# A change to a kernel

A Trainium2 kernel in Tile. Each change is traced through the code before it is run; then its result is given, and at the end why.

## The inputs

From the reference program:

~~~python
D_MODEL = 1024
BATCH = 1
SEQ = 512
DEPTH = 2
CHUNK = 64
N_META = 16
N_HEADS_A = 8
HEAD_DIM = 64
D_A = N_HEADS_A * HEAD_DIM
N_IDX_HEADS = 8
IDX_DIM = HEAD_DIM
TOPK_MAX = 256
POOL_WINDOWS = (2, 4, 8, 16)
N_POOL_GROUPS = len(POOL_WINDOWS)
D_B = D_MODEL // 2
POOL_GROUP_DIM = D_B // N_POOL_GROUPS
Q_BLOCK = 128
ROPE_THETA = 10000.0
EPS = 1e-6
NEG_INF = -1e30
IN_WIDTHS = (D_A, HEAD_DIM, HEAD_DIM, D_A, D_B, D_B, N_IDX_HEADS * IDX_DIM, IDX_DIM, N_IDX_HEADS, 2 * D_MODEL)
D_IN = sum(IN_WIDTHS)
kernel_name = 'hybrid_dsa_pool_gated_block'
_drawn_inputs = setup_inputs
def setup_inputs(seed: int = 0) -> dict:
    key = jax.random.key(seed)
    ks = jax.random.split(key, 12)
    def nrm(k, shape, scale):
        return scale * jax.random.normal(k, shape, jnp.float32)
    return {
        'x': nrm(ks[0], (BATCH, SEQ, D_MODEL), 1.0),
        'meta_tokens': nrm(ks[1], (N_META, D_MODEL), 1.0),
        'norm_gain': 1.0 + nrm(ks[2], (DEPTH, D_MODEL), 0.05),
        'w_in': nrm(ks[3], (DEPTH, D_MODEL, D_IN), D_MODEL ** -0.5),
        'q_norm_gain': 1.0 + nrm(ks[4], (DEPTH, HEAD_DIM), 0.05),
        'k_norm_gain': 1.0 + nrm(ks[5], (DEPTH, HEAD_DIM), 0.05),
        'pool_w': nrm(ks[6], (DEPTH, N_POOL_GROUPS, POOL_GROUP_DIM, POOL_GROUP_DIM), POOL_GROUP_DIM ** -0.5),
        'pool_b': nrm(ks[7], (DEPTH, D_B), 0.02),
        'pool_scale': 1.0 + nrm(ks[8], (DEPTH, D_B), 0.1),
        'w_branch_a': nrm(ks[9], (DEPTH, D_A, D_MODEL), D_A ** -0.5),
        'w_branch_b': nrm(ks[10], (DEPTH, D_B, D_MODEL), D_B ** -0.5),
        'w_out': nrm(ks[11], (DEPTH, D_MODEL, D_MODEL), D_MODEL ** -0.5),
    }
def setup_inputs(seed=0):
    import zlib
    import numpy as np
    out = dict(_drawn_inputs(seed))
    spreads = {}
    factors = {'q_norm_gain': 8.0, 'k_norm_gain': 8.0, 'pool_b': 6.016}
    for name, (base, spread) in spreads.items():
        noise = np.random.default_rng([zlib.crc32(name.encode()), seed]).standard_normal(out[name].shape)
        drawn = base * np.exp(spread * noise) if base else spread * noise
        out[name] = jnp.asarray(drawn.astype(out[name].dtype))
    for name, factor in factors.items():
        out[name] = (out[name] * factor).astype(out[name].dtype)
    return out
~~~

## The kernel

This version passes the check below. Parts that the changes do not touch are left out, as marked.

~~~python
from collections import deque
from contextlib import ExitStack, nullcontext
import concourse.bass as bass
import concourse.tile as tile
from concourse import mybir
from concourse._compat import with_exitstack
F32 = mybir.dt.float32
F32R = mybir.dt.float32r
AF = mybir.ActivationFunctionType
OP = mybir.AluOpType
AX = mybir.AxisListType
D = 1024
KT = D // 128
T = 528
NM = 16
NH = 8
HD = 64
EPS = 1e-6
BIG = 1e30
TAKEN = -3e38
IDX_SCALE = (NH ** -0.5) * (HD ** -0.5)
TOK = [(0, 16), (16, 128), (144, 128), (272, 128), (400, 128)]
HB = 272
NCOL = 968
LB = 6
# ... lines 26 to 35 left out
R_IDX = 3
UF = 2
QI = 3
LEAD = 5
NK = [144, 272, 400, 528]
KPARTS = [[(0, 144)], [(0, 272)], [(0, 400)], [(0, 272), (272, 256)]]
KV = 200
class Metered:
    def __init__(self, engine, cost):
        self.engine, self.cost, self.us = engine, cost, 0.0
    def __getattr__(self, name):
        fn = getattr(self.engine, name)
        def call(*a, **k):
# ... lines 49 to 54 stand in the diff
        n *= d
    return n
def pe_cost(name, out, a, b):
    if name == "transpose":
        return 0.082 if a.dtype == F32R else 0.107
    n = cols(b)
    if a.dtype == F32R:
        return max(n / 2167, 0.107)
    return 4 * n / 2400 / (2 if out.shape[0] <= 64 else 1)
def dve_cost(name, out, a=None, *rest):
    if name == "memset":
        return 0.1
    n = max(cols(out), cols(a))
    return 0.15 + n * (0.00052 if name in ("tensor_copy", "tensor_scalar") else 0.00104)
# ... lines 69 to 75 stand in the diff
    tmp = ctx.enter_context(tc.tile_pool(name="tmp", bufs=2))
    psum = ctx.enter_context(tc.tile_pool(name="psum", bufs=4, space=bass.MemoryType.PSUM))
    ctx.enter_context(tc.manual_schedule(engines={mybir.EngineType.PE, mybir.EngineType.DVE}))
    def f(ap):
        return ap.bitcast(F32)
    BANKS = {"d": 3, "a": 4, "v": 1}
    def bank(tag, dt=F32):
        return psum.tile([128, 512], dt, tag=tag, name=tag, bufs=BANKS[tag])
    def w_rows(w, c0, cols):
        return w.rearrange("(k p) e -> p k e", p=128)[:, :, c0:c0 + cols]
    chunks = []
    mixed, by_dma, plain, keep = set(), set(), set(), set()
    metas = {7: 0, 10: 1}
    for l in range(2):
        wi = w_rows(w_in[l], 0, w_in.shape[2])
        keep |= {len(chunks), len(chunks) + 2}
        chunks.append([(wi[:, :, 2176:2432], 0)])
        plain.add(len(chunks))
        chunks.append([(wi[:, :, 512:640], 0), (wi[:, :, 2688:2816], 128)])
# ... lines 95 to 105 left out
    def w_place():
        c = W["load"]
        W["load"] += 1
        kt = chunks[c][0][0].shape[1]
        raws[c] = [wpool.tile([128, kt // 2, 2048 // kt], F32, tag="raw", name="raw", bufs=4) for s in range(2)]
        return c
    def w_fetch(c, s):
        kt = chunks[c][0][0].shape[1]
        for src, o in chunks[c]:
            nc.sync.dma_start(raws[c][s][:, :, o:o + src.shape[2]], src[:, s * kt // 2:(s + 1) * kt // 2, :])
# ... lines 116 to 128 left out
        return wpool.tile([128, 1024], F32R, tag="w", name="w", bufs=8)
    def w_prep_enqueue(casts_first=False, after=None):
# ... lines 131 to 134 left out
        kt = chunks[c][0][0].shape[1]
        cols = 2048 // kt
# ... lines 137 to 142 left out
        parts = ready[c] = ([], [])
        def split(which):
            t = w_tile().rearrange("p (k e) -> p k e", e=cols)
            parts[which].extend(t[:, k] for k in range(kt // 2))
            return t
        his = {}
        def high(s):
            his[s] = split(0)
            act.copy(his[s], raws[c][s])
        def low(s):
            dve.tensor_sub(split(1), raws[c][s], f(his[s]))
# ... lines 154 to 156 left out
        def second():
            low(0)
            high(1)
        def minus(s):
            t = split(1)
            act.activation(t, raws[c][s], AF.Copy, scale=-1.0)
            gp.dma_start(t, raws[c][s], accum_op=OP.add)
        def plus(s):
            t = split(0)
            act.copy(t, raws[c][s])
# ... lines 167 to 169 left out
        def highs():
            with tc.issue_after(after[0]) if after else nullcontext():
# ... lines 172 to 175 left out
        elif c in by_dma:
            prep_q.extend((lambda: minus(0), lambda: minus(1), lambda: plus(0)))
            if c in metas:
                prep_q.append(lambda: meta_queries(metas[c], raws[c]))
            prep_q.append(lambda: plus(1))
        else:
            prep_q.extend((lambda: high(0), second, lambda: low(1)))
    def mixed_prep(c):
# ... lines 184 to 187 left out
        def hi(n):
            t = w_tile().rearrange("p (s k e) -> p s k e", s=2, k=4)
            ops[n] = t
            act.copy(t[:, 0], blk[src[n]])
        def lo(n):
            dve.tensor_sub(ops[n][:, 1], blk[src[n]], f(ops[n][:, 0]))
        def mix(eng, to, x, y, op):
            eng.tensor_tensor(blk[to], blk[x], blk[y], op=op)
# ... lines 196 to 201 left out
        def i2():
# ... lines 203 to 206 left out
            mix(dve, "a21", "a21", "a22", OP.add)
# ... lines 208 to 226 left out
        def counted(fn):
            def item():
                fn()
# ... lines 230 to 232 left out
        return [counted(fn) for fn in (i0, i1, i2, i3, i4, i5, i6, i7, i8)]
# ... lines 234 to 236 left out
    def chunk(ahead=True):
# ... lines 238 to 240 left out
        if ahead:
            w_prep_enqueue()
# ... lines 243 to 247 left out
    def later(fn, n=2):
        pend.append((count[0] + n, fn))
# ... lines 250 to 265 left out
    def group_done():
        count[0] += 1
        due = [p for p in pend if p[0] <= count[0]]
        for p in due:
            pend.remove(p)
        for p in due:
            p[1]()
        if prep_q and hold[0]:
            hold[0] -= 1
            prep_one()
        half_done()
        spare[0] += FULL * (pe.us - seen[0]) - (dve.us - seen[1])
        spare[0] = min(spare[0], CAP)
        seen[0], seen[1] = pe.us, dve.us
        while spare[0] > 0 and sel:
            before = dve.us
            try:
                next(sel[0])
            except StopIteration:
                sel.popleft()
            spare[0] -= dve.us - before
        seen[1] = dve.us
# ... lines 288 to 295 left out
    start = one.tile([128, 2, D], F32, tag="D", name="start")
    junk, mt = start[:, 0, :], start[:16, 1, :]
    dma = nc.sync.dma_start
    xt = one.tile([128, 4, D], F32, tag="C", name="xt")
    dma(consts[:, :128], c_tab[:, :128])
    dma(xt[:, 0, :D // 2], x[0, 0:128, :D // 2])
# ... lines 302 to 315 left out
        ps = bank("d")
# ... lines 317 to 322 left out
    dma(xt[:, 0, D // 2:], x[0, 0:128, D // 2:])
# ... lines 324 to 331 left out
    ident = consts[:, 0:128]
# ... lines 333 to 339 left out
    act.copy(identr, ident)
    mhalf = one.tile([128, 1], F32, name="mhalf")
    dve.memset(mhalf, -0.5)
    parT = one.tile([128, 32], F32, name="parT")
    rowed = one.tile([128, 6, 5], F32, name="rowed")
    rk0, rstd, ss0, e0, hr, ir = (rowed[:, i] for i in range(6))
    fold = one.tile([128, 32], F32, name="fold")
    psc = one.tile([128, 8], F32, name="psc")
    RES = [one.tile([128, KT, T], F32, tag="R", name="res")]
    dram = ctx.enter_context(tc.tile_pool(name="dram", bufs=1, space=bass.MemoryType.DRAM))
    KK = one.tile([128, 2, T], F32R, name="KK")
# ... lines 351 to 362 left out
        return tmp.tile([128, n], F32, tag=f"sm{n}", name=name, bufs=6)
    def sheet(n, name):
        if n > HB:
            return tmp.tile([128, 544], F32, tag="L", name=name, bufs=LB)
        return tmp.tile([128, HB], F32, tag="tt", name=name, bufs=6)
    def tables(l, keys):
        if keys:
            gk = tmp.tile([128, 64], F32, tag="gk", name="gk", bufs=1)
            gp.tensor_scalar(gk, gains[:, 1, l], -0.125, None, op0=OP.mult)
# ... lines 372 to 377 left out
        gp.tensor_tensor(Cg, ctab, bc(g), op=OP.mult)
        gp.tensor_tensor(Sg.rearrange("p t (a d) -> p t a d", a=2), s4, sw(g), op=OP.mult)
    def inv_rms(o, i, eng=gp):
        half = mhalf[:o.shape[0], :1].to_broadcast(list(o.shape))
        if i is not None:
            eng.tensor_scalar(o, i, EPS, None, op0=OP.add)
        return gp.tensor_tensor(o, o, half, op=OP.pow).ins
    hhi = one.tile([128, KT, T], F32R, name="hhi")
    hlo = one.tile([128, KT, T], F32R, name="hlo")
    H = hhi, hlo
    NF = [None]
    NM = []
    def norm_cols(l, rstd, tiles):
        a, b = TOK[tiles[0]][0], sum(TOK[tiles[-1]])
        rb = bank("a")
        for t in tiles:
            s, m = TOK[t]
            pe.transpose(rb[:, s - a:s - a + m], rstd[:m, t:t + 1].to_broadcast([m, 128]), ident[:m, :m])
        if a == 0:
            NF[0] = [one.tile([128, 4, T], F32, tag=tag, name="nf") for tag in ("Ahi", "Alo")]
        def column(k):
# ... lines 399 to 407 stand in the diff
                column(k)
                end = act.copy(hhi[:, k, a:a + n], nf[k])
            if k >= lag:
                j = k - lag
                (gp if j in pool else dve).tensor_sub(hlo[:, j, a:a + n], nf[j], f(hhi[:, j, a:a + n]))
        return end.ins
    def by_columns(ps, n, passes):
        for p, (h, w) in enumerate(passes):
            for k in range(KT):
# ... lines 417 to 430 stand in the diff
        dst = qm[:, 4 * g:4 * g + 4, :]
        later(lambda: meta_sum(ps, 256, lambda total: q_post(0, total, True, dst, g)), 1)
    def tok_group(t, w):
        e = 256
        s, m = TOK[t]
        ps = bank("d")
        for h in H:
            for k in range(KT):
                pe.matmul(ps[:m, :e], h[:, k, s:s + m], w[0][k][:, :e], start=k == 0 and h is hhi, stop=False)
                if h is hlo and k == 3:
                    half_done()
        for k in range(KT):
            pe.matmul(ps[:m, :e], hhi[:, k, s:s + m], w[1][k][:, :e], start=False, stop=k == KT - 1)
        return ps
    def plain_mm(ps, t, k, raw):
        s, m = TOK[t]
        pe.matmul(ps[:m, :KV], NF[0][k // 4][:, k % 4, s:s + m], raw[k // 4][:, k % 4, :KV], start=k == 0,
                  stop=k == KT - 1)
    def plain_trio(raw, mid):
        pss = [bank("v"), bank("d"), bank("d")]
        for k in range(KT):
# ... lines 452 to 454 left out
        by_columns(pss[0], KV, [(lambda k: NF[0][k // 4][:, k % 4, 0:32], lambda k: raw[k // 4][:, k % 4, :KV])])
        return pss
    def plain_group(t, raw):
        ps = bank("d")
        for k in range(KT):
# ... lines 460 to 463 left out
    def dense(w, mt_, a, n, rhs=H, kt=KT, late=False):
        ps = bank("d")
        c = slice(mt_ * 128, (mt_ + 1) * 128)
        steps = [(w[0], r, k) for k in range(kt) for r in rhs] + [(w[1], rhs[0], k) for k in range(kt)]
        if late:
            steps.sort(key=lambda e: e[2] == kt - 1 if late == "k" else e[1] is rhs[1])
        parts = max(n * kt // 1024, 1)
        for e, (ww, r, k) in enumerate(steps):
            pe.matmul(ps[:, :n], ww[k][:, c], r[:, k, a:a + n], start=e == 0, stop=e == len(steps) - 1)
            if (e + 1) % (len(steps) // parts) == 0 and e + 1 < len(steps):
                (group_done if (e + 1) * 4 // len(steps) == 2 and parts == 4 else half_done)()
        return ps
# ... lines 476 to 485 stand in the diff
            act.activation(ss[:m], ss[:m], AF.Relu, bias=e0[:m, t:t + 1])
            gp.tensor_tensor(rk0[:m, t:t + 1], ss[:m], mhalf[:m], op=OP.pow)
            half, raised, plain_ = hr[:m, t:t + 1], ir[:m, t:t + 1], rstd[:m, t:t + 1]
        else:
# ... lines 490 to 497 stand in the diff
            dve.tensor_tensor(t2[:m, 64 * g:64 * g + 64].rearrange("p (a d) -> p a d", a=2),
                              p2[:, g].rearrange("p (a d) -> p a d", a=2)[:, ::-1, :],
                              S[:m, t].rearrange("p (a d) -> p a d", a=2), op=OP.mult)
        if t:
# ... lines 502 to 508 stand in the diff
        else:
            act.activation(VM, ps[:m, 64:128], AF.Copy, scale=half)
            def meta_values():
                rp = bank("a")
                pe.matmul(rp[:, :64], repl, VM, start=True, stop=True)
                for h in range(NH):
                    dve.tensor_scalar(BV[:, h // 2, h % 2, :], rp[:, :64], hmask[:, h:h + 1], None, op0=OP.mult)
            later(meta_values, 3)
        gp.tensor_tensor(t1[:m, :128], t1[:m, :128], t2[:m, :128], op=OP.add)
        ks = tmp.tile([128, 4, 128], F32R, tag="P", name="ks", bufs=PB)
        k4 = ks[:m].rearrange("p (g a) (b d) -> p g a b d", g=2, b=2)
        b1 = v1[:, :, None, :].to_broadcast([m, 2, 2, 64])
        def second():
            if l == 0:
                dve.tensor_tensor(v1, v1, rowed[:m, 0:2, t:t + 1].to_broadcast([m, 2, 64]), op=OP.mult)
            else:
                dve.tensor_scalar(t1[:m, :64], t1[:m, :64], rk[:m], None, op0=OP.mult)
            act.copy(k4[:, :, 0], b1)
        def third():
            dve.tensor_sub(k4[:, :, 1], b1, f(k4[:, :, 0]))
        def trans():
            tp = bank("a", F32R)
            for j in range(4):
                pe.transpose(tp[:, j * 128:j * 128 + m], ks[:m, j, :], identr[:m, :m])
# ... lines 533 to 541 stand in the diff
        t1 = tmp.tile([128, HB], F32, tag="tt", name="t1", bufs=6)
        t2 = tmp.tile([128, HB], F32, tag="tt", name="t2", bufs=6)
        v1 = t1[:m, :256].rearrange("p (h d) -> p h d", h=4)
        C, S = (Cg[:m, t], Sg[:m, t]) if normed else (ctab[:m, t], stab[:m, t])
        dve.tensor_tensor(v1, p3, C[:, None, :].to_broadcast([m, 4, 64]), op=OP.mult)
        dve.tensor_tensor(t2[:m, :256].rearrange("p (h a d) -> p h a d", h=4, a=2), swapped(ps[:m, :256], 4),
                          S.rearrange("p (a d) -> p a d", a=2)[:, None, :, :].to_broadcast([m, 4, 2, 32]), op=OP.mult)
        if normed:
            sq = tmp.tile([128, HB], F32, tag="tt", name="sq", bufs=6)
            act.activation(sq[:m, :256], ps[:m, :256], AF.Square, scale=HD ** -0.5)
            ss = small(4, "ss4")
            rq = small(4, "rq")
        def norms():
            dve.tensor_reduce(ss[:m], sq[:m, :256].rearrange("p (h d) -> p h d", h=4), axis=AX.X, op=OP.add)
            inv_rms(rq[:m] if t == 0 else RQ[:, t - 1, 4 * g:4 * g + 4], ss[:m], dve)
        if normed and t == 0:
            norms()
        gp.tensor_tensor(t1[:m, :256], t1[:m, :256], t2[:m, :256], op=OP.add)
# ... lines 560 to 563 left out
        def second():
            if normed and t == 0:
                dve.tensor_tensor(v1, v1, rq[:m, :, None].to_broadcast([m, 4, 64]), op=OP.mult)
            act.copy(qs[:m, :, 0:64], v1)
            if normed and t:
                norms()
        def third():
            dve.tensor_sub(qs[:m, :, 64:128], v1, f(qs[:m, :, 0:64]))
        def trans():
            tp = bank("a", F32R)
            for h in range(4):
                pe.transpose(tp[:, h * 128:h * 128 + m], qs[:m, h, :], identr[:m, :m])
            act.copy(dst, f(tp).rearrange("p (h c) -> p h c", h=4)[:, :, :m])
        later(second, 1)
        later(third, QN if normed else QI)
        later(trans, QN + 1 if normed else QI + 1)
    SC = {}
    def index_steps(i, g, qS):
        n = NK[i]
        for hh in range(4):
            h = 4 * g + hh
            r = tmp.tile([128, 544], F32, tag="L", name="r", bufs=LB)
            for o, w in KPARTS[i]:
# ... lines 587 to 590 left out
                act.activation(r[:, o:o + e], ps[:, :e], AF.Relu, scale=wab[:, i - 1, h:h + 1])
            later(lambda h=h, r=r: accumulate(i, h, r), 1)
            yield
    def accumulate(i, h, r):
        n = NK[i]
        if h == 0:
            SC[i] = tmp.tile([128, n], F32, tag=f"sc{i}", name=f"sc{i}", bufs=1)
            dve.tensor_scalar(SC[i], r[:, :n], wsg[:, i - 1, 0:1], 0.0, op0=OP.mult, op1=OP.add)
        else:
            dve.scalar_tensor_tensor(SC[i], r[:, :n], wsg[:, i - 1, h:h + 1], SC[i], op0=OP.mult, op1=OP.add)
        if h == NH - 1:
            dve.memset(SC[i][0:64, n - 64:n], -BIG)
            if i % 2:
                sel.append(topk_steps([i - 1, i]))
    X0 = {name: one.tile([128, n], F32, name=f"late_{name}") for name, n in (("w", NH), ("abs", 4), ("sign", 4))}
    def late_weights():
        wp = bank("a")
        w4 = X0["w"].rearrange("p (g a b) -> p a g b", g=2, a=2)
        for a in range(2):
            pe.matmul(wp[64 * a:64 * a + 64, :4].rearrange("p (g b) -> p g b", g=2), ident[:, 64:128], w4[:, a],
                      start=True, stop=True)
        act.activation(X0["abs"], wp[:, :4], AF.Abs, scale=IDX_SCALE)
        act.activation(X0["sign"], wp[:, :4], AF.Sign, scale=-1.0)
    def late_queries(g, raw, now):
        ps = bank("d")
        for k in range(KT):
            for a in range(2):
                pe.matmul(ps[64 * a:64 * a + 64, :128], NF[0][k // 4][:, k % 4, 80:144],
                          raw[k // 4][:, k % 4, 128 * a:128 * a + 128], start=k == 0, stop=k == KT - 1,
                          skip_group_check=True)
        def post():
            p3 = ps[:, :128].rearrange("p (h d) -> p h d", h=2)
            t1 = tmp.tile([128, HB], F32, tag="tt", name="t1", bufs=6)
            t2 = tmp.tile([128, HB], F32, tag="tt", name="t2", bufs=6)
            v1 = t1[:, :128].rearrange("p (h d) -> p h d", h=2)
            dve.tensor_tensor(v1, p3, ctab0[:, None, :].to_broadcast([128, 2, 64]), op=OP.mult)
            dve.tensor_tensor(t2[:, :128].rearrange("p (h a d) -> p h a d", h=2, a=2), swapped(ps[:, :128], 2),
                              stab0.rearrange("p (a d) -> p a d", a=2)[:, None, :, :].to_broadcast([128, 2, 2, 32]),
                              op=OP.mult)
            gp.tensor_tensor(t1[:, :128], t1[:, :128], t2[:, :128], op=OP.add)
            qs = tmp.tile([128, 2, 128], F32R, tag="P", name="qs", bufs=PB)
            dst = tmp.tile([128, 2, 128], F32R, tag="B", name="q0", bufs=8)
            def trans():
                tp = bank("a", F32R)
                for b in range(2):
                    pe.transpose(tp[:, b * 128:b * 128 + 128], qs[:, b, :], identr)
                act.copy(dst, f(tp)[:, :256].rearrange("p (h c) -> p h c", h=2))
            later(lambda: act.copy(qs[:, :, 0:64], v1), 1)
            later(lambda: dve.tensor_sub(qs[:, :, 64:128], v1, f(qs[:, :, 0:64])), QI)
            later(trans, QI + 1)
            later(lambda: fill.append(late_scores(g, dst)), FI - 1)
        if now:
            post()
        else:
            later(post, 1)
    def late_scores(g, q):
        n = NK[0]
        for b in range(2):
# ... lines 649 to 653 left out
            act.activation(r[:, n - 1::-1], ps[:, :n], AF.Relu, scale=X0["abs"][:, e:e + 1])
            later(lambda e=e, r=r: late_sum(e, r), 1)
            yield
    def late_sum(e, r):
        n = NK[0]
        if e == 0:
            SC[0] = tmp.tile([128, n], F32, tag="sc0", name="sc0", bufs=1)
            dve.tensor_scalar(SC[0], r[:, :n], X0["sign"][:, 0:1], 0.0, op0=OP.mult, op1=OP.add)
        else:
            dve.scalar_tensor_tensor(SC[0], r[:, :n], X0["sign"][:, e:e + 1], SC[0], op0=OP.mult, op1=OP.add)
        if e == 3:
            later(late_fold, 1)
    def late_fold():
        n = NK[0]
        ps = bank("a")
        for a in range(2):
            pe.matmul(ps[64:128, :n], ident[:, 64 * a:64 * a + 64], SC[0], start=a == 0, stop=a == 1)
# ... lines 671 to 673 left out
    def topk_steps(tiles):
        for rnd in range(16):
            now = [i for i in tiles if i or rnd < 2]
# ... lines 677 to 684 left out
        for i in tiles:
            dve.tensor_scalar(SC[i], SC[i], TAKEN, BIG, op0=OP.not_equal if i else OP.is_equal, op1=OP.mult)
# ... lines 687 to 692 left out
    def attention(ensure):
        st, pvs, pms, turned = {}, {}, {}, []
        def logits(u):
            i, j = divmod(u, 4)
            if j == 0:
                ensure(i)
                pms[i] = tmp.tile([128, NH, 16], F32, tag="pm", name="pm")
                dve.tensor_scalar(NR[:, i], RQ[:, i], -1.0, None, op0=OP.mult)
            st[u] = []
            for hh in range(2):
                h = 2 * j + hh
                qS = QS[i, h // 4][:, h % 4, :]
                for pi, (o, w) in enumerate(KPARTS[i]):
# ... lines 706 to 709 left out
        def soft(u):
# ... lines 711 to 713 left out
            L = {}
            for hh, pi, o, w, ps in st[u]:
# ... lines 716 to 718 left out
                dve.tensor_tensor_reduce(L[hh][:, o:o + e], ps[:, :e], SC[i][:, n - 1::-1] if i == 0 else SC[i][:, o:o + e], 1.0,
                                         3e38 if pi == 0 else mn[:, hh:hh + 1], op0=OP.add, op1=OP.min,
                                         accum_out=mn[:, hh:hh + 1])
            dve.tensor_tensor(mn, mn, RQ[:, i, 2 * j:2 * j + 2], op=OP.mult)
            for hh in range(2):
                h = 2 * j + hh
                act.activation(L[hh][:, :n], L[hh][:, :n], AF.Exp, scale=NR[:, i, h:h + 1], bias=mn[:, hh:hh + 1],
                               accum_out=sm[:, hh:hh + 1])
            st[u] = L, sm
        def scale(u):
# ... lines 729 to 737 left out
        def turn(u):
            i = u // 4
            L = st[u]
            pts = []
            for b0 in range(1, i + 2, 2):
                bs = [b for b in (b0, b0 + 1) if b <= i + 1]
                tp = bank("a")
# ... lines 745 to 761 left out
        def meta_turn(i):
            tp = bank("a")
# ... lines 764 to 776 left out
        for u in range(-1, 17):
# ... lines 778 to 784 left out
            if u >= 1:
                turned.append(u - 1)
                if u % 4 == 0 or (u > 8 and u % 2 == 0):
                    while turned:
                        values(turned.pop(0))
# ... lines 790 to 799 left out
    def meta_attn(qm):
        ps = bank("a")
# ... lines 802 to 807 left out
        dve.tensor_reduce(mn, ps[:, :16], axis=AX.X, op=OP.min)
        act.activation(lt[:, :16], ps[:, :16], AF.Exp, scale=-1.0, bias=mn, accum_out=sm)
# ... lines 810 to 812 left out
        dve.tensor_scalar(lt[:, :16], lt[:, :16], rs, None, op0=OP.mult)
        yield
        tp = bank("a")
        pe.transpose(tp[:16, :128], lt[:, :16], ident)
        pt = tmp.tile([128, 4, 2, 16], F32, tag="P", name="pt", bufs=PB)
        act.copy(pt[:16], tp[:16, :128].rearrange("p (a b c) -> p a b c", a=4, b=2))
# ... lines 819 to 824 left out
        dve.tensor_tensor(dst, pv[:, :64].rearrange("p (a c) -> p a c", a=4), dst, op=OP.mult)
        split_q.append((0, 16))
        yield
    def sums_of_h(l, s0, n2):
        ts_ = one.tile([128, 2, 2, 4, T // 2], F32R, tag="R", name="hsum")
        c0, c1 = slice(s0, s0 + n2), slice(s0 + n2, s0 + 2 * n2)
        far = dram.tile([128, 2, 2, 2, n2], F32, name=f"far{l}")
        nf = NF[0]
        t1_ = []
        def sums(g):
            k = slice(2 * g, 2 * g + 2)
# ... lines 836 to 840 left out
            act.copy(ts_[:, 1, 0, k, :n2], a1)
            act.copy(ts_[:, 0, 0, k, :n2], b1)
        def lows(g):
            k = slice(2 * g, 2 * g + 2)
# ... lines 845 to 850 left out
        def fetch(w, g):
            if (w, g) == (0, 1):
                back[w, g] = [(slice(k, k + 1), sheet(n2, "hsheet")[:, None, :n2]) for k in (2, 3)]
            else:
                t = tmp.tile([128, T], F32, tag="B", name="hsheet", bufs=8) if w == 0 else sheet(T, "hsheet")
                back[w, g] = [(slice(2 * g, 2 * g + 2), t[:, :2 * n2].rearrange("p (k c) -> p k c", k=2))]
            for k, t in back[w, g]:
                dma(t, far[:, w, g, k.start - 2 * g:k.stop - 2 * g])
        def high(w, g):
            if w == 0 and not t1_:
                t1_.append(one.tile([128, 2, 4, T // 2], F32R, tag="Alo", name="hsum1"))
            for k, t in back[w, g]:
                act.copy(H[0][:, k, c1] if w else t1_[0][:, 0, k, :n2], t)
# ... lines 864 to 885 left out
    ROLES = [(0, 1, 2), (2, 0, 1), (1, 2, 0)]
    NEEDS = {"a11": 1, "a12": 2, "s2": 4, "s1": 5, "s3": 6, "s4": 7, "a22": 8}
    def mix_gates(zb, ta, s0, n2, operands, splits, alos):
        base = popped[0] - progress[W["use"]]
        for q in range(8):
# ... lines 891 to 893 left out
            w_prep_enqueue()
            bs = [bank("d") for _ in range(3)]
            U, S, X = (bs[r] for r in ROLES[q % 3])
            done = [0]
            def product(ps, name, start):
                while progress[c] <= NEEDS[name]:
                    prep_one()
                B, wt = operands[name], ops[name]
                for k in range(4):
                    for e, (x, y) in enumerate(((0, 0), (0, 1), (1, 0))):
                        pe.matmul(ps[:, :n2], wt[:, x, k], B(y, k), start=start and k == e == 0,
                                  stop=k == 3 and e == 2, skip_group_check=True)
            def end():
                done[0] += 1
                group_done()
                while prep_q and (popped[0] < base + 9 * q + LEAD + done[0] * 9 // 7 or (q == 7 and done[0] > 4)):
                    prep_one()
            def gate(eh, t, src, in_sheet):
                j = 2 * q + eh
                cs = slice(s0 + t * n2, s0 + (t + 1) * n2)
                if q < 4:
                    th = src if in_sheet else sheet(n2, "th")[:, :n2]
                    act.activation(th, src, AF.Tanh, scale=0.5)
                    d = zb[:, j, cs]
                    later(lambda: dve.scalar_tensor_tensor(d, th, 1.0, d, op0=OP.add, op1=OP.mult), 2)
                else:
                    act.activation(ta[j - KT][:, cs], src, AF.Tanh, scale=0.5)
            def total(eh, t, ps, part):
                o = sheet(n2, "c")[:, :n2]
                dve.tensor_tensor(o, ps[:, :n2], part, op=OP.add)
                gate(eh, t, o, True)
            def out(ps, name):
                o = sheet(n2, name)[:, :n2]
                act.copy(o, ps[:, :n2])
                return o
            if q >= 4:
                for j in (2 * q - KT, 2 * q + 1 - KT):
                    ta[j] = tmp.tile([128, T], F32, tag="B", name="ta", bufs=8)
# ... lines 932 to 934 left out
            product(X, "a12", True)
# ... lines 936 to 938 left out
            total(0, 0, X, p1)
# ... lines 940 to 942 left out
            end()
            if q == 7:
                alos()
            product(U, "s3", False)
            total(1, 1, U, p5)
            end()
            product(S, "s4", False)
            end()
            product(U, "a22", False)
            total(0, 1, S, u)
            gate(1, 0, U[:, :n2], False)
            end()
# ... lines 955 to 964 stand in the diff
            tp = bank("v" if t == 0 else "a")
# ... lines 966 to 987 stand in the diff
            dve.tensor_tensor(w, w, parT[:, 4 * s + k:4 * s + k + 2, None].to_broadcast([128, 2, KV]), op=OP.mult)
    def x_mm(ps, t, ks):
        s, m = TOK[t]
        for k in ks:
# ... lines 992 to 1021 stand in the diff
        x_mm(ps2, 2, range(2))
        column = norm_cols(0, rstd, (2,))
# ... lines 1024 to 1059 stand in the diff
    room = [None]
    for l in range(2):
        full = [(0, 0, HB, 0), (1, HB, T - HB, 0)]
        halves = full if l == 0 else [(1, 16, T - 16, 0)]
        KI[0] = one.tile([128, 2, T], F32R, tag="C", name="KI")
        kept = dram.tile([128, KT, T], F32, name="kept0") if l == 0 else rows_kept
        def turn_rows(k):
            t = room[0][:, k % 4]
            dve.transpose(t, RES[0][:, k, 16:])
            rows_ = rows_kept.rearrange("(b i) f -> i b f", i=32)
            def leave():
                for a in range(4):
                    dma(rows_[:, :, k * 128 + 32 * a:k * 128 + 32 * a + 32],
                        t[32 * a:32 * a + 32].rearrange("p (b j) -> p b j", j=32))
            later(leave, 1)
        rate[0] = R_IDX
        def index_queries(t, g, w):
            qi = tmp.tile([128, 4, 128], F32R, tag="B", name="qi", bufs=8)
            ps = tok_group(t, w)
            later(lambda: q_post(t, ps, False, qi), 1)
            later(lambda: fill.append(index_steps(t - 1, g, qi)), FI)
# ... lines 1081 to 1084 left out
        else:
            pss = plain_trio(raws[kv], hooks[0])
            w = chunk()
            W["use"] += 1
            for t in (1, 2):
                later(lambda t=t, ps=pss[t]: kv_post(l, t, ps), 1)
            later(lambda ps=pss[0]: meta_sum(ps, KV, lambda total: kv_post(l, 0, total)), 1)
            group_done()
        turns = deque(range(4, KT))
        def late_chunk(g, c, now=False):
            late_queries(g, raws.pop(c), now)
            w_load()
        if l == 0:
# ... lines 1098 to 1108 stand in the diff
            halved = hooks[1]()
            group_done()
            order = ("q", 2), ("k", 3), ("k", 4), ("q", 3), ("q", 4)
        for what, t in order:
            if what == "k":
                ps = plain_group(t, raws[kv])
                later(lambda t=t, ps=ps: kv_post(l, t, ps), 1)
            else:
                index_queries(t, 0, w)
# ... lines 1118 to 1123 stand in the diff
                w_prep_enqueue(True, (halved,))
        w = chunk()
        for t in range(1, 5):
            if t == 1:
                late_chunk(1, early_raw + 2)
            else:
                index_queries(t, 1, w)
            for k in (2 * t - 2, 2 * t - 1) if l == 0 else ():
                dma(kept[:, k, :], RES[0][:, k, :])
            group_done()
        s0, n2 = (0, T // 2) if l == 0 else (16, (T - 16) // 2)
        early, late, last_sum, operands = sums_of_h(l, s0, n2)
        def queries(g):
            w = chunk()
            for t in range(1, 5):
                dst = QS[t - 1, g] = tmp.tile([128, 4, 128], F32R, tag="B", name="qq", bufs=8)
                ps = tok_group(t, w)
                later(lambda t=t, ps=ps, dst=dst: q_post(t, ps, True, dst, g), 1)
                group_done()
        tables(l, False)
        sb = one.tile([128, 4, T], F32, tag="D", name="silb")
        for c in range(2):
            w = chunk()
            for mi in range(2):
                j = 2 * c + mi
                for hf, a, n, o in halves:
                    ps = dense(w, mi, a, n)
                    th = sheet(n, "th")
                    act.activation(th[:, :n], ps[:, :n], AF.Tanh, scale=0.5)
                    later(lambda th=th, ps=ps, j=j, a=a, n=n: dve.scalar_tensor_tensor(
                        sb[:, j, a:a + n], th[:, :n], 1.0, ps[:, :n], op0=OP.add, op1=OP.mult), 1)
                    group_done()
                    if hf and early:
                        early.popleft()()
        pw = tmp.tile([128, 4, 128], F32, tag="B", name="pw", bufs=8)
        nc.sync.dma_start(pw, pool_w[l].rearrange("g c d -> c g d"))
        mhi = one.tile([128, 4, T], F32R, tag="Ahi", name="mhi")
        mlo = one.tile([128, 4, T], F32R, tag="Alo", name="mlo")
        def finish(j, u, cur):
            dve.scalar_tensor_tensor(cur[:, 16:544], cur[:, 16:544], 1.0 / (2 << j), u[:, 16:544], op0=OP.mult,
                                     op1=OP.subtract)
        def mix(j, u, pj, l=l, pw=pw, sb=sb, mhi=mhi, mlo=mlo, halves=halves):
            b = parT[:, 16 + 4 * l + j:17 + 4 * l + j]
            s = psc[:, 4 * l + j:4 * l + j + 1]
            pss = []
            for hf, a, n, o in halves:
                ps = bank("a")
                pe.matmul(ps[:, :n], pw[:, j, :], pj[:, 16 + a:16 + a + n], start=True, stop=True)
                pss.append(ps)
            def second():
                for (hf, a, n, o), ps in zip(halves, pss):
                    d = sb[:, j, a:a + n]
                    dve.scalar_tensor_tensor(d, ps[:, :n], b, d, op0=OP.add, op1=OP.mult)
                    act.activation(mhi[:, j, a:a + n], d, AF.Copy, scale=s)
            def third():
                for hf, a, n, o in halves:
                    dve.scalar_tensor_tensor(mlo[:, j, a:a + n], sb[:, j, a:a + n], s, f(mhi[:, j, a:a + n]),
                                             op0=OP.mult, op1=OP.subtract)
            later(second, 1)
            later(third, 2)
        drain()
        for c in (1, 0):
            w = chunk()
            for mi in (1, 0):
                j = 2 * c + mi
                u = tmp.tile([128, 544], F32, tag="L", name="u", bufs=LB)
                gp.memset(u[:, 0:16], 0.0)
                for hf, a, n, o in full:
                    ps = dense(w, mi, a, n)
                    act.copy(u[:, 16 + a:16 + a + n], ps[:, :n])
                    group_done()
                cur, other = u, None
                for e in range(j + 1):
# ... lines 1197 to 1199 left out
                    gp.tensor_tensor(nxt[:, lo_:544], cur[:, lo_:544], cur[:, lo_ - d:544 - d], op=OP.add)
                    other = cur if cur is not u else None
                    cur = nxt
                gp.tensor_tensor(cur[:, 16:32], cur[:, 16:32], rect[:, j, :], op=OP.mult)
                later(lambda j=j, u=u, cur=cur: finish(j, u, cur), UF + j // 2)
                later(lambda j=j, u=u, cur=cur: mix(j, u, cur), UF + 1 + j // 2)
        zb = one.tile([128, KT, T], F32, tag="C", name="zb")
        ta = {}
        queries(0)
        sa = one.tile([128, 4, T], F32, tag="D", name="sila")
        SIL["a"] = sa
        for c in range(2):
            w = chunk()
            for mi in range(2):
                j = 2 * c + mi
                for hf, a, n, o in halves:
                    ps = dense(w, mi, a, n)
                    th = sheet(n, "th")
                    act.activation(th[:, :n], ps[:, :n], AF.Tanh, scale=0.5)
                    later(lambda th=th, ps=ps, j=j, a=a, n=n: dve.scalar_tensor_tensor(
                        sa[:, j, a:a + n], th[:, :n], 1.0, ps[:, :n], op0=OP.add, op1=OP.mult), 1)
                    group_done()
# ... lines 1222 to 1232 left out
        fill.append(attend())
# ... lines 1234 to 1237 left out
        for c in range(2):
# ... lines 1239 to 1241 left out
            for mi in range(4):
                j = 4 * c + mi
                for hf, a, n, o in halves:
                    ps = dense(w, mi, a, n, (mhi, mlo), 4)
                    act.copy(zb[:, j, a:a + n], ps[:, :n])
                    if late and (l == 1 or hf):
                        late.popleft()()
                    group_done() if hf else half_done()
        hold[0] = 10 ** 6
        last_sum()
        ahi = one.tile([128, 4, T], F32R, tag="Ahi", name="ahi")
        alo = one.tile([128, 4, T], F32R, tag="Alo", name="alo")
        alo_q = []
        def splits():
            while split_q:
                a, n = split_q.pop(0)
                act.copy(ahi[:, :, a:a + n], sa[:, :, a:a + n])
                alo_q.append((a, n))
# ... lines 1260 to 1268 left out
        for c in range(2):
            w = chunk()
            for mi in range(4):
                j = 4 * c + mi
                for hf, a, n, o in (halves if l == 0 else [(0, 16, HB - 16, 0), (1, HB, T - HB, 0)]):
                    ps = dense(w, mi, a, n, (ahi, alo), 4, True)
                    d = ta[j][:, a:a + n]
                    dve.scalar_tensor_tensor(d, d, 1.0, ps[:, :n], op0=OP.add, op1=OP.mult)
                    dve.tensor_add(d, d, zb[:, j, a:a + n])
                    act.copy(hhi[:, j, a:a + n], d)
                    if j < KT - 1:
                        pool_end = gp.tensor_sub(hlo[:, j, a:a + n], d, f(hhi[:, j, a:a + n]))
                    else:
                        dve.tensor_sub(hlo[:, j, a:a + n], d, f(hhi[:, j, a:a + n]))
                    if hf:
                        group_done()
                if c == 0:
                    if mi == 0:
                        RES[0] = one.tile([128, KT, T] if l == 0 else [128, 4, D], F32, tag="R", name="res")
# ... lines 1288 to 1292 left out
        if l == 0:
            with tc.issue_after(pool_end.ins):
                tables(1, True)
            sq = tmp.tile([128, 544], F32, tag="L", name="sqs", bufs=LB)
# ... lines 1297 to 1306 left out
                        t = tmp.tile([128, HB], F32, tag="tt", name="tq", bufs=6)
# ... lines 1308 to 1310 left out
                        t = last[hf] = tmp.tile([128, HB], F32, tag="tt", name="tl", bufs=6)
# ... lines 1312 to 1325 left out
            room[0] = one.tile([128, 4, 512], F32, tag="D", name="turned")
# ... lines 1327 to 1357 left out
                    ot = tmp.tile([128, HB], F32, tag="tt", name="ot", bufs=6)
# ... lines 1359 to 1362 left out
_OUT = (1, 512, 1024)
# ... lines 1364 to 1386 left out
def kernel(**inputs):
# ... lines 1388 to 1396 left out
    for name, a in given:
        arrays[f"in_{name}_dram"] = a
        args.append(nc.dram_tensor(f"in_{name}_dram", a.shape, mybir.dt.from_np(a.dtype), kind="ExternalInput").ap())
    args.append(nc.dram_tensor("out_0_dram", _OUT, F32, kind="ExternalOutput").ap())
# ... lines 1401 to 1404 left out
~~~

## The check

Each version is built for the chip and then run in the instruction-level simulator with its race detector on. The run must end, and the outputs must be finite and agree with the reference within bounds. A version can fail by a data race, a semaphore race, a deadlock, NaN or inf, wrong values, a read of memory that it has not written, or a refusal by the build. The simulator fills memory that was never written with NaN and refuses most reads of bytes that still belong to an earlier tile. Tile gives a tile its slot at its first write; tiles of one tag take their slots in the order in which the code first writes them, while other ready work may be reordered; a deadlock over slots is found when the kernel is built.

## Change 1, to the kernel above

~~~diff
--- before.py
+++ after.py
@@ -49,6 +49,15 @@
             self.us += self.cost(name, *a)
             return fn(*a, **k)
         return call
+class Ordered:
+    def __init__(self, engine, pin):
+        self.engine, self.pin, self.pinned = engine, pin, False
+    def __getattr__(self, name):
+        fn = getattr(self.engine, name)
+        def call(*a, **k):
+            made = fn(*a, **k)
+            return self.pin(made) if self.pinned else made
+        return call
 def cols(ap):
     n = 1
     for d in ap.shape[1:]:
@@ -69,7 +78,7 @@
 @with_exitstack
 def tile_block(ctx: ExitStack, tc: tile.TileContext, x, meta, w_in, pool_w, w_a, w_b, w_out, rows, hgain, c_tab, out):
     nc = tc.nc
-    act, gp = nc.scalar, nc.gpsimd
+    act, gp = (Ordered(engine, tc.keep_in_program_order) for engine in (nc.scalar, nc.gpsimd))
     pe, dve = Metered(nc.tensor, pe_cost), Metered(nc.vector, dve_cost)
     one = ctx.enter_context(tc.tile_pool(name="one", bufs=1))
     wpool = ctx.enter_context(tc.tile_pool(name="wpool", bufs=2))
@@ -399,9 +408,9 @@
             dve.scalar_tensor_tensor(NF[0][k // 4][:, k % 4, a:b], RES[0][:, k, a:b],
                                      parT[:, l * 8 + k:l * 8 + k + 1], rb[:, :b - a], op0=OP.mult, op1=OP.mult)
         return column
-    def norm_half(l, hf, rstd, lag=1, pool=(1, 3, 5, 7), done=False):
+    def norm_half(l, hf, rstd, lag=1, pool=(1, 3, 5, 7)):
         a, n = (0, HB) if hf == 0 else (HB, T - HB)
-        column = (lambda k: None) if done else norm_cols(l, rstd, (0, 1, 2) if hf == 0 else (3, 4))
+        column = norm_cols(l, rstd, (0, 1, 2) if hf == 0 else (3, 4))
         nf = [NF[0][k // 4][:, k % 4, a:a + n] for k in range(KT)]
         for k in range(KT + lag):
             if k < KT:
@@ -417,14 +426,14 @@
                 j = slice(32 * (k % 4), 32 * (k % 4) + 32)
                 pe.matmul(ps[j, :n], h(k), w(k), start=p == 0 and k < 4, stop=p == len(passes) - 1 and k >= 4,
                           skip_group_check=True)
-    def meta_sum(ps, n, then, lag=1):
+    def meta_sum(ps, n, then):
         part = tmp.tile([128, HB], F32, tag="tt", name="part", bufs=6)
         act.copy(part[:, :n], ps[:, :n])
         def add():
             total = bank("a")
             pe.matmul(total[:16, :n], fold[:, :16], part[:, :n], start=True, stop=True)
             then(total)
-        later(add, lag)
+        later(add, 1)
     def meta_queries(g, raw):
         ps = bank("d")
         by_columns(ps, 256, [(lambda k: NM[k // 4][:, k % 4, :], lambda k: raw[k // 4][:, k % 4, :])])
@@ -476,10 +485,15 @@
     def swapped(ap, h):
         return ap.rearrange("p (h a d) -> p h a d", h=h, a=2)[:, :, ::-1, :]
     turned = [None]
-    def kv_post(l, t, ps):
+    def kv_post(l, t, ps, lag=0):
         s, m = TOK[t]
         p2 = ps[:m, :256].rearrange("p (g c) -> p g c", g=2)[:, :, 0:64]
-        sq = tmp.tile([128, 64], F32, tag="tt", name="sq", bufs=6)
+        if l == 0:
+            room_ = tmp.tile([128, T], F32, tag="B", name="kt", bufs=8)
+            t1, t2, sq = room_[:, :128], room_[:, 128:256], room_[:, 256:320]
+        else:
+            sq = tmp.tile([128, 64], F32, tag="tt", name="sq", bufs=6)
+            t1, t2 = (tmp.tile([128, HB], F32, tag="tt", name=name, bufs=6) for name in ("t1", "t2"))
         ss = small(1, "ss")
         act.activation(sq[:m], ps[:m, 0:64], AF.Square, scale=HD ** -0.5, accum_out=ss[:m])
         if l == 0:
@@ -490,8 +504,6 @@
             rk = small(1, "rk")
             inv_rms(rk[:m], ss[:m])
             half, raised, plain_ = 0.5, IDX_SCALE, 1.0
-        t1 = tmp.tile([128, HB], F32, tag="tt", name="t1", bufs=6)
-        t2 = tmp.tile([128, HB], F32, tag="tt", name="t2", bufs=6)
         v1 = t1[:m, :128].rearrange("p (g d) -> p g d", g=2)
         for g, (C, S) in enumerate(((Cg, Sg), (ctab, stab))):
             dve.tensor_tensor(v1[:, g], p2[:, g], C[:m, t], op=OP.mult)
@@ -502,7 +514,7 @@
             act.activation(V[:, t - 1, :], ps[:, 64:128], AF.Copy, scale=half)
             if t == 1:
                 act.activation(X0["w"], ps[:, 192:200], AF.Copy, scale=plain_)
-                later(late_weights, 2 if l == 0 else 1)
+                later(late_weights, 1)
             else:
                 act.activation(wab[:, t - 2], ps[:, 192:200], AF.Abs, scale=raised)
                 act.activation(wsg[:, t - 2], ps[:, 192:200], AF.Sign)
@@ -533,9 +545,9 @@
             t4 = f(tp).rearrange("p (g j c) -> p g j c", g=2, j=2)
             act.copy(KK[:, :, s:s + m], t4[:, 0, :, :m])
             turned[0] = act.copy(KI[0][:, :, s:s + m], t4[:, 1, :, :m]).ins
-        later(second, 1)
-        later(third, 2)
-        later(trans, 4 if t else 3)
+        later(second, 1 + lag)
+        later(third, 2 + lag)
+        later(trans, 4 + lag)
     def q_post(t, ps, normed, dst, g=0):
         s, m = TOK[t]
         p3 = ps[:m, :256].rearrange("p (h d) -> p h d", h=4)
@@ -955,10 +967,9 @@
             splits()
             ready.pop(c)
     dve.memset(ss0, 1.0)
-    copied, squared = {}, {}
     def x_rows(t):
         return mt if t == 0 else xt[:, t - 1, :]
-    def x_turn(t, parts=(0, 4), on_act=(4,), behind=None):
+    def x_turn(t, parts=(0, 4), on_act=(4,)):
         s, m = TOK[t]
         kk = KT if t == 0 else 4
         for k0 in parts:
@@ -966,22 +977,29 @@
             for k in range(kk):
                 c = (k0 + k) * 128
                 pe.transpose(tp[:, k * m:(k + 1) * m], x_rows(t)[:, c:c + 128], ident[:m, :m])
-            with tc.issue_after(behind) if behind else nullcontext():
-                copied[t] = (act.copy if k0 in on_act else dve.tensor_copy)(
-                    RES[0][:, k0:k0 + kk, s:s + m], tp[:, :kk * m].rearrange("p (k c) -> p k c", k=kk)).ins
+            (act.copy if k0 in on_act else dve.tensor_copy)(
+                RES[0][:, k0:k0 + kk, s:s + m], tp[:, :kk * m].rearrange("p (k c) -> p k c", k=kk))
+    def x_square(t):
+        m = TOK[t][1]
+        act.activation(junk[:m], x_rows(t), AF.Square, scale=D ** -0.5, accum_out=ss0[:m, t:t + 1])
     def x_roots(tiles):
-        for t in tiles:
-            m = TOK[t][1]
-            with tc.issue_after(copied[t - 1]) if t > 2 else nullcontext():
-                squared[t] = act.activation(junk[:m], x_rows(t), AF.Square, scale=D ** -0.5,
-                                            accum_out=ss0[:m, t:t + 1]).ins
         c = slice(tiles[0], tiles[-1] + 1)
-        with tc.issue_after(inv_rms(rstd[:, c], ss0[:, c])):
-            gp.tensor_scalar(e0[:, c], ss0[:, c], EPS, EPS * EPS, op0=OP.mult, op1=OP.add)
-    def row_scales(tiles):
-        c = slice(tiles[0], tiles[-1] + 1)
-        dve.tensor_scalar(hr[:, c], rstd[:, c], 0.5, None, op0=OP.mult)
-        dve.tensor_scalar(ir[:, c], rstd[:, c], IDX_SCALE, None, op0=OP.mult)
+        inv_rms(rstd[:, c], ss0[:, c])
+        gp.tensor_scalar(e0[:, c], ss0[:, c], EPS, EPS * EPS, op0=OP.mult, op1=OP.add)
+        gp.tensor_scalar(hr[:, c], rstd[:, c], 0.5, None, op0=OP.mult)
+        gp.tensor_scalar(ir[:, c], rstd[:, c], IDX_SCALE, None, op0=OP.mult)
+    def split(a, n, between=lambda: None):
+        for b, eng in enumerate((gp, dve)):
+            k, c = slice(4 * b, 4 * b + 4), slice(a, a + n)
+            act.copy(hhi[:, k, c], NF[0][b][:, :, c])
+            eng.tensor_sub(hlo[:, k, c], NF[0][b][:, :, c], f(hhi[:, k, c]))
+            if b == 0:
+                between()
+    def first_split():
+        for b in range(2):
+            NM.append(tmp.tile([128, 4, 32], F32, tag="pm", name="nm"))
+            act.copy(NM[b], NF[0][b][:, :, 0:32])
+        split(0, TOK[2][0])
     def gained(s):
         for k in (0, 2):
             w = raws[kv][s][:, k:k + 2, :KV]
@@ -992,30 +1010,32 @@
             pe.matmul(ps[:m, :KV], RES[0][:, k, s:s + m], raws[kv][k // 4][:, k % 4, :KV], start=k == 0,
                       stop=k == KT - 1)
     def first_keys():
+        act.pinned = gp.pinned = True
         tp = bank("d")
         pe.transpose(tp[:, :32], par, ident[:32, :32])
         dve.tensor_copy(parT, tp[:, :32])
-        x_roots((0, 1))
+        x_square(0)
         x_turn(1, (0,))
+        x_turn(0, (0,), (0,))
         spin(W1)
         gained(0)
         ps1, ps2 = bank("d"), bank("d")
         x_mm(ps1, 1, range(2))
-        x_turn(1, (4,), behind=squared[1])
+        x_square(1)
+        x_turn(1, (4,))
+        x_roots((0, 1))
         x_mm(ps1, 1, range(2, 4))
-        x_turn(0, (0,), ())
         gained(1)
         x_mm(ps1, 1, range(4, 6))
         column = norm_cols(0, rstd, (0, 1))
         for k in range(3):
             column(k)
         x_mm(ps1, 1, range(6, KT))
+        x_square(2)
         x_roots((2,))
         x_turn(2)
         for k in range(3, KT):
             column(k)
-        dve.tensor_scalar(psc, parT[:, 24:32], 0.5, None, op0=OP.mult)
-        dve.tensor_reduce(fold, ident.rearrange("p (j c) -> p c j", j=4), axis=AX.X, op=OP.add)
         tables(0, True)
         ps0 = bank("v")
         by_columns(ps0, KV, [(lambda k: RES[0][:, k, 0:32], lambda k: raws[kv][k // 4][:, k % 4, :KV])])
@@ -1024,36 +1044,34 @@
         x_mm(ps2, 2, range(2, 4))
         for k in range(4):
             column(k)
+        x_square(3)
         x_turn(3)
         for k in range(4, KT):
             column(k)
         x_mm(ps2, 2, range(4, KT))
-        row_scales((0, 1, 2))
         kv_post(0, 1, ps1)
+        x_square(4)
         x_roots((3, 4))
         ps3 = bank("d")
         x_mm(ps3, 3, range(4))
-        kv_post(0, 2, ps2)
-        meta_sum(ps0, KV, lambda total: kv_post(0, 0, total), 2)
+        split(TOK[2][0], 128)
         x_turn(4)
         x_mm(ps3, 3, range(4, KT))
-        halved = norm_half(0, 0, None, KT, (1, 3, 5, 7), True)
-        for b in range(2):
-            NM.append(tmp.tile([128, 4, 32], F32, tag="pm", name="nm"))
-            with tc.issue_after(halved):
-                act.copy(NM[b], NF[0][b][:, :, 0:32])
+        kv_post(0, 2, ps2)
+        meta_sum(ps0, KV, lambda total: kv_post(0, 0, total))
         column = norm_cols(0, rstd, (3, 4))
         ps4 = bank("d")
         x_mm(ps4, 4, range(KT))
-        group_done()
         for k in range(KT):
             column(k)
-        row_scales((3, 4))
-        kv_post(0, 3, ps3)
+        kv_post(0, 3, ps3, 1)
         w_prep_enqueue(True)
         w = chunk()
         W["use"] += 1
-        kv_post(0, 4, ps4)
+        split(HB, T - HB, lambda: kv_post(0, 4, ps4, 1))
+        act.pinned = gp.pinned = False
+        dve.tensor_scalar(psc, parT[:, 24:32], 0.5, None, op0=OP.mult)
+        dve.tensor_reduce(fold, ident.rearrange("p (j c) -> p c j", j=4), axis=AX.X, op=OP.add)
         return w
     hooks = {0: lambda: None}
     rows_kept = dram.tile([T - 16, D], F32, name="kept1")
@@ -1098,11 +1116,9 @@
             late_chunk(0, early_raw, True)
             del raws[kv]
             w_load()
-            halved = norm_half(0, 1, None, KT, (1, 3, 5, 7), True)
             group_done()
             index_queries(2, 0, w)
             group_done()
-            w_prep_enqueue(True, turned)
             order = ("q", 3), ("q", 4)
         else:
             late_chunk(0, early_raw, True)
@@ -1118,6 +1134,8 @@
             if l and t > 2:
                 turn_rows(turns.popleft())
             group_done()
+            if l == 0:
+                w_prep_enqueue(True, turned) if t == 3 else first_split()
             if (what, t) == ("k", 4):
                 del raws[kv]
                 w_load()
~~~

### Trace

**Step 1. Hunks in order.**
- `Ordered`: a wrapper that hands each made instruction to `tc.keep_in_program_order` while `pinned` is set. `act` and `gp` become wrappers.
- `norm_half` loses `done`; `meta_sum` loses `lag` and its add now runs one group after the call.
- `kv_post`: for `l == 0`, `t1`, `t2` and `sq` come from one tag "B" tile of 528 floats; for `l == 1` they stay in "tt". New `lag` on second, third and trans. Trans for t = 0 goes from 3 to 4. `late_weights` is at 1.
- `x_turn`, `x_square`, `x_roots`: the `issue_after` edges go; `hr` and `ir` move from `dve` to `gp`.
- `split` and `first_split`: write `hhi`, `hlo`, `NM`.
- `first_keys`: reordered, pinned, without its `group_done()`; `psc` and `fold` are written at its end.
- The l = 0 branch drops `halved`; the loop calls `w_prep_enqueue(True, turned)` at t = 3 and `first_split()` at t = 4.

**Step 2. Is `fold` read before it is written?** The reader is `pe.matmul(total[:16, :n], fold[:, :16], part[:, :n]...)` inside `add`, queued by `later(add, 1)`. The printed runner of `pend` is `group_done`, and the new `first_keys` has none. The first one follows `late_chunk(0, early_raw, True)`, after `dve.tensor_reduce(fold, ...)` has been issued. `psc` is read only in `mix`. Both writes come first.

**Step 3. Statistics.** `x_square(0)` and `x_square(1)` precede `x_roots((0, 1))`; `x_square(2)` precedes `x_roots((2,))`; 3 and 4 precede `x_roots((3, 4))`. `norm_cols` transposes `rstd` after the matching roots each time. For t = 0 only 16 rows are squared, but `dve.memset(ss0, 1.0)` fills the rest. `hr`, `ir` and `e0` for t = 1, 2 exist before `kv_post(0, 1, ps1)`, and for t = 3, 4 before those calls. All operands are in SBUF, so GpSimd may take them; the Trainium skill's PSUM page bars it only from PSUM.

**Step 4. `x_turn(0, (0,), (0,))`.** kk = 8, m = 16, so 128 columns of bank "v" are written and ACT copies them to `RES[0][:, 0:8, 0:16]`. `ps0 = bank("v")` comes later and takes the slot after that copy. Its operand `RES[0][:, k, 0:32]` needs tokens of tiles 0 and 1; `x_turn(1, (0,))` and `x_turn(1, (4,))` both precede it.

**Step 5. PSUM slots under pinning.** Tag "d" has 3: tp, ps1, ps2, then ps3 and ps4 (what `spin` takes is in lines left out). ps4 at worst needs ps1, whose readers are all issued at once in `kv_post(0, 1, ps1)`, before `x_mm(ps4, ...)`. The next taker, `late_queries`, can need ps2, read in `kv_post(0, 2, ps2)`. Tag "a" has 4: turn 1 twice, rb(0,1), turn 2 twice, rb(2), turn 3 twice, turn 4 twice, rb(3,4). The seventh has a slot at the latest after rb(0,1), whose last `column(7)` is before `x_turn(3)`. The tenth has a slot at the latest after rb(2), whose columns are finished before `x_turn(4)`. All four compute engines follow program order here and every wait points backward, so no cycle forms.

**Step 6. Tag "B".** `room_` is 528 floats, equal to the `ta` tile, so the tag does not grow. Four rooms are written in `first_keys`, one in the deferred `kv_post(0, 0)`: five of 8. The last read of each is `third`, at groups 2 or 3. `q0` and `qi` take slots only at `act.copy(dst, ...)`, at group 4 and later. Fields 0:128, 128:256 and 256:320 are disjoint and inside 528.

**Step 7. Splits.** `split(144, 128)` follows all eight columns of tile 2; `split(HB, 256)` follows those of tiles 3 and 4; `first_split` covers 0:144. `index_queries` for t = 2, 3, 4 read 144:528 only. Columns 0:144 of `hhi` and `hlo` are first read by `dense` with a = 0, after the loop. `late_queries` reads `NF`. Shapes agree: [128, 4, n] on both sides.

**Step 8. Is `NM` filled too late?** Its reader is `meta_queries`, queued with preparation of chunks 7 and 10. At t = 4 of the first loop only chunk 0 is in use, and preparation runs a few chunks ahead. `first_split` comes before that.

**Step 9. `turned[0]`.** Call the count at `first_keys` zero. Groups: `late_chunk` 1, index t = 2 is 2, t = 3 is 3, t = 4 is 4. `kv_post(0, 1)` and `(0, 2)` turn at 4. The queue entry using `turned` is added after group 3. At group 4, `due` runs before `prep_one`, so the value is set; the earlier code had the same distance with one more group on both sides.

**Step 10. `KI` columns 0:16.** `kv_post(0, 0)` runs at 1, its trans at 5. `late_scores` reads 144 keys, tiles 0 and 1. It is appended at `FI - 1`, counted from zero because `late_queries` is called with `now`. In layer 1 the base b gives trans at b + 6 and the append at b + FI. So the score reads do not precede the write if FI is at least 6, since `due` finishes before `half_done()`. With FI = 5, allowed by the query transpose at QI + 1 = 4, scores could be issued one group early and read unwritten keys. FI and the body of `half_done` are in lines left out, so this is a possible margin loss, not a demonstrated fault.

**Step 11. Tag "P".** Without the extra group, `qs` of index t = 2 is first written at group 3, before `ks` of tiles 1 and 2 are transposed at 4. Seven tiles may be wanted. PB is left out, but ACT is unpinned by then, and the DVE reader of that `qs` is at group 5, after those PE reads. The copy only waits.

**Step 12. Wrapper and leftovers.** `inv_rms` takes `.ins` of what the pin returns, which the code shows no contradiction to. No printed line still uses `copied`, `squared`, `row_scales` or the `done` of `norm_half`; `halved` is used only under ("k", 4), which l = 0 never meets.

**Step 13. Weighing.** No printed line gives a failure. The riskiest new access is the score read of `KI` columns 0:16 against trans at group 5; `p[1]()` running before `half_done()` closes it if FI is 6 or more. A read of unwritten keys is the main alternative. The forecast is a pass.

Verdict before the run: it passes the check (chance of passing: 70 in 100).

### Result

The version passed the check.

## Why change 1 passed

A near version deadlocked:

~~~text
DeadlockException: Deadlock detected!
Tile raw_635 (needed by I-637, InstDMACopy from kernel.py::124) is waiting for a slot of tag 'raw' (without tag= or offset=, a tile's tag is its name) of pool 'wpool' (bufs=4); all of that tag's slots are held by raw_430, raw_431, raw_434, raw_435.
Tile t2_455 (needed by I-457, InstTensorTensor from kernel.py::50) is waiting for a slot of tag 'tt' of pool 'tmp' (bufs=6); all of that tag's slots are held by t1_281, t1_327, t1_365, t1_391, t1_423, t1_454.
If the tiles on a line above must be live at the same time, raise bufs= for their tag or give some of them another tag.
  line 1416, in kernel: with tile.TileContext(nc) as tc:
~~~

From that version to this one:

~~~diff
--- before.py
+++ after.py
@@ -489,5 +489,10 @@
         s, m = TOK[t]
         p2 = ps[:m, :256].rearrange("p (g c) -> p g c", g=2)[:, :, 0:64]
-        sq = tmp.tile([128, 64], F32, tag="tt", name="sq", bufs=6)
+        if l == 0:
+            room_ = tmp.tile([128, T], F32, tag="B", name="kt", bufs=8)
+            t1, t2, sq = room_[:, :128], room_[:, 128:256], room_[:, 256:320]
+        else:
+            sq = tmp.tile([128, 64], F32, tag="tt", name="sq", bufs=6)
+            t1, t2 = (tmp.tile([128, HB], F32, tag="tt", name=name, bufs=6) for name in ("t1", "t2"))
         ss = small(1, "ss")
         act.activation(sq[:m], ps[:m, 0:64], AF.Square, scale=HD ** -0.5, accum_out=ss[:m])
@@ -500,6 +505,4 @@
             inv_rms(rk[:m], ss[:m])
             half, raised, plain_ = 0.5, IDX_SCALE, 1.0
-        t1 = tmp.tile([128, HB], F32, tag="tt", name="t1", bufs=6)
-        t2 = tmp.tile([128, HB], F32, tag="tt", name="t2", bufs=6)
         v1 = t1[:m, :128].rearrange("p (g d) -> p g d", g=2)
         for g, (C, S) in enumerate(((Cg, Sg), (ctab, stab))):
~~~

The easiest place to break was tag "tt", 6 slots, at the first `group_done()`.

In the near version each layer-0 `kv_post` took `sq`, `t1` and `t2` there. `t1` lives until `third` reads `b1`. `first_keys` calls `kv_post` four times with no `group_done()`, and `late_queries` (`now`) adds a fifth `t1`. Group 1 runs the seconds of tiles 1 and 2, then the meta `add`, whose `kv_post(0, 0)` writes a sixth `t1`. Its `t2` is a seventh request. The thirds that would free slots come at groups 2 and 3, later on DVE, whose order is fixed by `manual_schedule`.

The message fits: `t2_455` waits while six `t1` tiles, `t1_281` to `t1_454`, hold the tag. Which call made each is likely, not printed. The `raw_635` wait is likely a consequence.

`room_ = tmp.tile([128, T], F32, tag="B", name="kt", bufs=8)` moves all three out: five rooms of 8, and of those `t1` tiles only the late query's stays in "tt".

In the kernel before the change, `meta_sum(..., 2)` put the meta `add` at group 2, behind the thirds of tiles 1 and 2, so these ran before `kv_post(0, 0)`; a `group_done()` also stood between the second and the third `kv_post`.

The deciding rule has two halves. That a tile gets its slot at its first write is stated under "The check"; that the slot comes back only after the tile's last access is how Tile releases tiles, and the message, with six `t1` tiles still holding their slots, fits it.

On a chip. No chip run of this version is shown, and a pass in the simulator leaves that open.

The trace in hindsight. Step 6 decided it: the count of five rooms in 8 slots of "B" is right. But no step counts "tt", the tag the room relieves, so the near version's deadlock was not seen, and step 13 ranks the `KI` read as riskiest instead.

Step 9 is false in "one more group on both sides": before the change, too, `kv_post(0, 1)` was called at count 0 and turned at 4, and the entry was queued after group 3. The counts are equal.

Step 5's "no cycle forms" covers PSUM only.

Steps 8, 10 and 11 rested on left-out lines (`meta_queries` timing, `FI`, `half_done`, `PB`). The pass shows that no fault arose there in the simulator; it does not give `FI`.

To carry over. When a change removes a step that drains deferred work, count for every tag the tiles whose last reader is still deferred, including the next call's second tile, against `bufs`, and check whether the freeing reader sits later on an engine kept in program order.
